# A change to a kernel

A Trainium2 kernel in Tile. Each change is traced through the code before it is run; then its result is given, and at the end why.

## The inputs

From the reference program:

~~~python
D_MODEL = 1024
BATCH = 1
SEQ = 512
DEPTH = 2
D_MIX = D_MODEL
D_GROUP = D_MIX // 4
HY_PROJ = 3 * D_GROUP
HY_SHORT = 3
HY_POS_DIM = 33
HY_FILT_HIDDEN = 64
HY_FAST_DECAY_PCT = 0.3
HY_SLOW_DECAY_PCT = 1.5
HY_DECAY_TARGET = 1e-2
M_HEADS = 4
M_HEADDIM = D_GROUP // M_HEADS
M_STATE = 64
M_GROUPS = 2
M_CONV = 5
M_CHUNK = 128
M_XBC = D_GROUP + 2 * M_GROUPS * M_STATE
M_PROJ = D_GROUP + M_XBC + 2 * M_HEADS
A_HEADS = 4
A_HEADDIM = D_GROUP // A_HEADS
A_PATTERNS = ((128, 1), (512, 4), (2048, 16))
A_PROJ = 3 * D_GROUP
N_BUCKETS = 32
MAX_DISTANCE = 1024
H_HEADS = 4
H_EXPAND = D_GROUP // H_HEADS
H_HEADDIM = D_GROUP // H_HEADS
H_CHUNK = 32
H_PROJ = 5 * D_GROUP
N_IN = HY_PROJ + M_PROJ + A_PROJ + H_PROJ
N_EXPERTS = 16
EC_CAPACITY = 2
D_FF_EXPERT = 1024
EPS = 1e-6
F32 = jnp.float32
kernel_name = "hybrid_parallel_heads_encoder"
~~~

The reference program's inputs, by name, type and shape:

~~~text
x: float32 [1, 512, 1024]
w_in: float32 [2, 1024, 3592]
w_out: float32 [2, 1024, 1024]
norm_mix_w: float32 [2, 1024]
norm_ffn_w: float32 [2, 1024]
hy_conv_w: float32 [2, 3, 768]
hy_pos_w1: float32 [2, 33, 64]
hy_pos_b1: float32 [2, 64]
hy_pos_w2: float32 [2, 64, 64]
hy_pos_b2: float32 [2, 64]
hy_sin_freq: float32 [2, 64]
hy_pos_w3: float32 [2, 64, 512]
hy_filt_bias: float32 [2, 256]
m_conv_w: float32 [2, 5, 512]
m_conv_b: float32 [2, 512]
m_dt_bias: float32 [2, 2, 4]
m_A_log: float32 [2, 2, 4]
m_D: float32 [2, 4]
m_norm_w: float32 [2, 256]
rel_bias: float32 [32, 4]
hg_lb: float32 [2, 2, 256]
hg_norm_w: float32 [2, 64]
router_w: float32 [2, 1024, 16]
moe_w_gate: float32 [2, 16, 1024, 1024]
moe_w_up: float32 [2, 16, 1024, 1024]
moe_w_down: float32 [2, 16, 1024, 1024]
final_norm_w: float32 [1024]
~~~

## The kernel

This version passes the check below. Parts that the changes do not touch are left out, as marked.

~~~python
import math
from contextlib import ExitStack
import numpy as np
import concourse.bass as bass
import concourse.tile as tile
from concourse import mybir
from concourse._compat import with_exitstack
F32 = mybir.dt.float32
F32R = mybir.dt.float32r
BF = mybir.dt.bfloat16
I32 = mybir.dt.int32
U8 = mybir.dt.uint8
AF = mybir.ActivationFunctionType
ALU = mybir.AluOpType
AX = mybir.AxisListType
PSUM = bass.MemoryType.PSUM
P = 128
D = 1024
L = 512
NL = 2
NE = 16
EPS = 1e-6
KEY = 2.0 ** 100
TIE = 2.0 ** -60
FLOOR = -41.0
# ... lines 26 to 28 left out
C_ID, C_LE, C_GE, C_IOTA, C_N = 0, 128, 256, 384, 448
def shape_constants():
# ... lines 31 to 37 left out
    same = (p[:, None] // 32) == (p[None, :] // 32)
# ... lines 39 to 47 left out
    tk = 2.0 * np.pi * eo[:, None] * f[None, :] / (2 * L)
    kdft = (np.stack([np.cos(tk), np.sin(tk)]) * (2.0 / (2 * L))).astype(f32)
    t = np.linspace(0.0, 1.0, L, dtype=f32)[:, None]
    ang_pos = (f32(2.0 * math.pi) * np.arange(L, dtype=f32) / f32(L)).astype(f32)
    bands = np.linspace(1e-4, 15, 16, dtype=f32)
    ang = (ang_pos[:, None] * bands[None, :]).astype(f32)
    z = np.concatenate([t, np.cos(ang), -np.sin(ang)], axis=-1).astype(f32)
    lo = math.log(1e-2) / 1.5
    hi = math.log(1e-2) / 0.3
    deltas = np.abs(np.linspace(lo, hi, 256, dtype=f32))
    decay = np.exp(-t * deltas[None, :]).astype(f32)[eo]
    d = np.arange(511, -512, -1)
    n = np.abs(d)
    nf = np.maximum(n, 1).astype(f32)
    large = 8 + (np.log(nf / f32(8)) / f32(math.log(128.0)) * f32(8)).astype(np.int32)
    bucket = (d > 0) * 16 + np.where(n < 8, n, np.minimum(large, 15))
    mult = (n <= 64).astype(int) + ((n <= 256) & (n % 4 == 0)) + (n % 16 == 0)
    oh = np.zeros((33, 1024), f32)
    oh[bucket, np.arange(1023)] = 1.0
    oh[32, :1023] = np.where(mult > 0, np.log(np.maximum(mult, 1)), -1e30)
    return {
        "c_pack": c, "c_hmask": m, "c_dft": dft, "c_idft": idft, "c_kdft": kdft,
        "c_zT": np.ascontiguousarray(z.T), "c_decay": decay, "c_bucket": oh,
    }
NN, NB, NW, NS, NG, NEP, NPA = 9, 13, 2, 3, 9, 2, 3
CONSTS = ["c_pack", "c_hmask", "c_dft", "c_idft", "c_kdft", "c_zT", "c_decay", "c_bucket"]
SCALE = ((0, 0, 0, 0), (1, 0, 1, 0))
@with_exitstack
def encoder(ctx: ExitStack, tc: tile.TileContext, d, out, dbg=None, stages=None, nlayers=NL):
    nc = tc.nc
    V, A, G, T, SY = nc.vector, nc.scalar, nc.gpsimd, nc.tensor, nc.sync
    stages = stages or {"hyena", "mamba", "attn", "hgrn", "moe"}
    cp = ctx.enter_context(tc.tile_pool(name="cp", bufs=1))
    slots = {"H": (12, 4096), "N": (NN, 4096), "B": (NB, 4096), "W": (NW, 8192), "S": (NS, 8448),
             "G": (NG, 2048), "E": (NEP, 2048)}
    pools = {k: ctx.enter_context(tc.tile_pool(name="p" + k, bufs=n)) for k, (n, _) in slots.items()}
    sm = ctx.enter_context(tc.tile_pool(name="sm", bufs=2))
    psa = ctx.enter_context(tc.tile_pool(name="psa", bufs=NPA, space=PSUM))
    psb = ctx.enter_context(tc.tile_pool(name="psb", bufs=8 - NPA, space=PSUM))
    dp = ctx.enter_context(tc.tile_pool(name="dp", bufs=1, space=bass.MemoryType.DRAM))
    cnt = [0]
    made = {}
    def nm(s):
        cnt[0] += 1
        return f"{s}_{cnt[0]}"
    def tagged(pool, tag, shape, dt, name, **kw):
        t = pool.tile([P] + list(shape), dt, tag=tag, name=nm(name), **kw)
        made[t.name] = tag
        return t
    def tl(tag, shape, name, dt=F32):
        return tagged(pools[tag], tag, shape, dt, name)
    def small(shape, name, dt=F32, bufs=1):
        return tagged(sm, "s_" + name, shape, dt, name, bufs=bufs)
    def bank_a(name):
        return tagged(psa, "a", [512], F32, name)
    def bank_b(name):
        return tagged(psb, "b", [512], F32, name)
    def page(shape, name, dt=F32):
        return tl("G", shape, name, dt)
    def no_sync(ins, after, reason):
        tc.add_manual_dep(ins, after.name, mybir.DependencyInfo(
            mybir.DependencyClass.NoSync, mybir.DependencyReason.DATA), reason=reason)
    def slots_in_order():
        last, seen = {}, set()
        for ins in list(nc.cur_bb.bb.instructions):
            for o in ins.outs:
                ap = getattr(o, "bass_ap", None)
                n = ap.tensor.name if ap is not None else None
                if n in made and n not in seen:
                    seen.add(n)
                    tag = made[n]
                    if tag in last and last[tag] is not ins:
                        no_sync(ins, last[tag], "slots in program order")
                    last[tag] = ins
    def act_set(name, after=None):
        p = tc.keep_in_program_order(A.preload_act_table_set(name))
        if after is not None:
            no_sync(p.ins, after.ins, "after the functions of another set")
    def load(dst, src):
        tc.keep_in_program_order(A.dma_start(dst, src))
    LNEXP = "natural_log_exp_and_others"
    def show(name, ap):
        if dbg and name in dbg:
            SY.dma_start(dbg[name], ap)
    X = [tl("H", [D], "x") for _ in range(4)]
    xr = d["x"].rearrange("b (t p) d -> p (b t) d", p=P)
    pk = cp.tile([P, C_N], F32, name="pk")
    nmix = cp.tile([P, NL, 8], F32, name="nmix")
    for t in range(4):
        SY.dma_start(X[t], xr[:, t, :])
        if t == 0:
            A.dma_start(pk, d["c_pack"])
        if t == 1:
            A.dma_start(nmix, d["norm_mix_w"].rearrange("l (j p) -> p l j", p=P))
    def xrow(t):
        return X[t]
# ... lines 144 to 146 left out
    ones = cp.tile([P, 1], F32, name="ones")
    V.memset(ones, 1.0)
    eps = cp.tile([P, 1], F32, name="eps")
    V.memset(eps, EPS)
    ones_b = cp.tile([P, 1], BF, name="ones_b")
    V.memset(ones_b, 1.0)
    id_b = cp.tile([P, P], BF, name="id_b")
    V.tensor_copy(id_b, ident)
    id3 = cp.tile([P, 32], BF, name="id3")
    for i in range(3):
        V.tensor_copy(id3[32 * i:32 * i + 32], ident[32 * i:32 * i + 32, 32 * i:32 * i + 32])
    neg_b = cp.tile([P, 2, P], BF, name="neg_b")
    for i in range(2):
        V.tensor_scalar(neg_b[:, i], tri[i], -1.0, 1e30, op0=ALU.add, op1=ALU.mult)
    tie = cp.tile([P, 896], BF, name="tie")
# ... lines 162 to 164 left out
    hmask = cp.tile([P, 2, P], U8, name="hmask")
# ... lines 166 to 168 left out
    def param_columns(l):
        rows = page([P], "prow")
        ld = SY.dma_start
        def put(r, ap, n):
            ld(rows[r:r + n, :], ap)
        put(R_NMIX, d["norm_mix_w"][l].rearrange("(j p) -> j p", p=P), 8)
        put(R_HCW, d["hy_conv_w"][l].rearrange("k (j p) -> (k j) p", p=P), 18)
# ... lines 176 to 178 left out
        put(R_LB, d["hg_lb"].rearrange("l e (j p) -> (l e j) p", p=P), 8)
        ld(rows[R_HGN:R_HGN + 1, :].rearrange("o (h c) -> o h c", h=2),
           d["hg_norm_w"][l:l + 1, None, :].to_broadcast([1, 2, 64]))
        for r, n in ((R_FRQ, "hy_sin_freq"), (R_B1, "hy_pos_b1"), (R_B2, "hy_pos_b2")):
            put(r, d[n].rearrange("l c -> (l c)")[None, :], 1)
        put(R_NFFN, d["norm_ffn_w"][l].rearrange("(j p) -> j p", p=P), 8)
        ps = bank_b("prT")
        T.transpose(ps[:, :R_N], rows[:R_N, :], ident[:R_N, :R_N])
        cols = cp.tile([P, R_N], F32, name=f"cols{l}")
        V.tensor_copy(cols, ps[:, :R_N])
        return cols
    def lower_bounds(cols):
        c0, c1 = cols[:, R_LB:R_LB + 4], cols[:, R_LB + 4:R_LB + 8]
        m = small([4], "lb_m")
        e = small([2, 4], "lb_e")
# ... lines 194 to 199 left out
        V.reciprocal(s, s)
        V.tensor_mul(e, e, s[:, None, :].to_broadcast([P, 2, 4]))
        lb = cp.tile([P, 4], F32, name="lb1")
        V.tensor_add(lb, e[:, 0], e[:, 1])
        V.tensor_sub(lb, lb, e[:, 0])
        ln1m = cp.tile([P, 4], F32, name="ln1m")
        V.tensor_scalar(ln1m, lb, -1.0, 1.0, op0=ALU.mult, op1=ALU.add)
        V.tensor_scalar_max(ln1m, ln1m, 2.0 ** -60)
        A.activation(ln1m, ln1m, AF.Ln)
        return lb, ln1m
    def rsqrt(dst, ss, n, name):
        w = ss.shape[-1]
        v = small([w], f"rv{w}", bufs=2)
        t = small([w], f"rt{w}", bufs=2)
        A.activation(t, ss, AF.Ln, scale=1.0 / n, bias=eps)
        root = A.activation(dst, t, AF.Exp, scale=-0.5)
        V.tensor_scalar(v, ss, -0.5 / n, -0.5 * EPS, op0=ALU.mult, op1=ALU.add)
        V.tensor_mul(t, dst, dst)
        V.tensor_mul(t, t, v)
        V.scalar_tensor_tensor(dst, t, 1.5, dst, op0=ALU.add, op1=ALU.mult)
        return root
    def squares(ss, x, junk):
        for n in range(2):
            c = slice(n * 512, (n + 1) * 512)
            A.activation(junk[:, c], x[:, c], AF.Square, accum_out=ss[:, n:n + 1])
    def row_rstd(ss, name):
        n = ss.shape[1]
        r = small([n], "rr" + name, bufs=4)
        V.tensor_add(ss[:, :, 0], ss[:, :, 0], ss[:, :, 1])
        rsqrt(r, ss[:, :, 0], D, name)
        return r
    def norm_T(l, rows):
        hl = [[tl("H", [2, L], "hT", F32R) for _ in range(4)] for _ in range(2)]
        def scaled(q):
            xs = [tl("B", [D], "xn") for _ in range(2)]
            ss = small([2, 2], "ssmix", bufs=2)
            for i in range(2):
                next(rows, None)
                squares(ss[:, i], xrow(2 * q + i), xs[i])
            r = row_rstd(ss, "mix")
            for i in range(2):
                if SCALE[l][2 * q + i]:
                    G.tensor_scalar(xs[i], xrow(2 * q + i), r[:, i:i + 1], 0.0, op0=ALU.mult, op1=ALU.add)
                else:
                    A.activation(xs[i], xrow(2 * q + i), AF.Copy, scale=r[:, i:i + 1])
            return xs
        def turned(q, xs):
            for k in range(8):
                if k % 2 == 0:
                    ps = bank_b("xT")
                for i, xn in enumerate(xs):
                    o = (2 * (k % 2) + i) * P
                    T.transpose(ps[:, o:o + P], xn[:, k * P:(k + 1) * P], ident)
                src = ps[:, (k % 2) * 256:(k % 2) * 256 + 256]
                w = nmix[:, l, k:k + 1]
                h, o = (hl[i][k // 2][:, k % 2, q * 256:(q + 1) * 256] for i in range(2))
                A.activation(h, src, AF.Copy, scale=w)
                V.scalar_tensor_tensor(o, src, w, h.bitcast(F32), op0=ALU.mult, op1=ALU.subtract)
        xs = scaled(0)
        if l == 0:
            turned(0, xs)
        ys = scaled(1)
        if l > 0:
            turned(0, xs)
        turned(1, ys)
        return ([hl[0][k // 2][:, k % 2] for k in range(8)], [hl[1][k // 2][:, k % 2] for k in range(8)])
    def split(raw, dst_hi, dst_lo, pool=False):
        if pool:
            A.activation(dst_hi, raw, AF.Copy)
            G.tensor_sub(dst_lo, raw, dst_hi.bitcast(F32))
        else:
            G.tensor_scalar(dst_hi, raw, 1.0, 0.0, op0=ALU.mult, op1=ALU.add)
            (G if pool is None else V).tensor_sub(dst_lo, raw, dst_hi.bitcast(F32))
    def w_raw(l, c0, n):
        raw = tl("W", [8, n], "wraw")
        SY.dma_start(raw, d["w_in"][l][:, c0:c0 + n].rearrange("(k p) c -> p k c", p=P))
        return raw
    def proj_cm(hT, raw, c, pool=False):
        H, Lo = hT
        w = tl("S", [2, 8, P], "whl", F32R)
        split(raw[:, :, c:c + P], w[:, 0], w[:, 1], pool)
        ps = bank_a("pcm")
        for k in range(8):
            T.matmul(ps, w[:, 0, k, :], H[k], start=(k == 0), stop=False)
            T.matmul(ps, w[:, 0, k, :], Lo[k], start=False, stop=False)
            T.matmul(ps, w[:, 1, k, :], H[k], start=False, stop=(k == 7))
        return ps
    def proj_tm(l, hT, pieces, use, pool=False, wdt=None):
        H, Lo = hT
        n = sum(w for _, w in pieces)
        ws = [tl("S", [2, 4, n], "wtm", F32R) for _ in range(2)]
        o = 0
        for c0, w in pieces:
            raw = w_raw(l, c0, w) if w > 8 else wdt
            for q in range(2):
                split(raw[:, 4 * q:4 * q + 4], ws[q][:, 0, :, o:o + w], ws[q][:, 1, :, o:o + w], pool)
            o += w
        for t in range(4):
            ps = bank_a("ptm")
            dst = ps[:, :n]
            for k in range(8):
                h, g = H[k][:, t * P:(t + 1) * P], Lo[k][:, t * P:(t + 1) * P]
                w = ws[k // 4]
                T.matmul(dst, h, w[:, 0, k % 4], start=(k == 0), stop=False)
                T.matmul(dst, h, w[:, 1, k % 4], start=False, stop=False)
                T.matmul(dst, g, w[:, 0, k % 4], start=False, stop=(k == 7))
            use(t, ps)
            yield 2.6
    def run(*gens):
        for g in gens:
            for _ in g:
                pass
    def weave(*streams):
        at = [0.0] * len(streams)
        live = set(range(len(streams)))
        while live:
            i = min(live, key=lambda j: at[j] / streams[j][0])
            w = next(streams[i][1], None)
            if w is None:
                live.discard(i)
            else:
                at[i] += w
    def chain(*gens):
        for g in gens:
            yield from g
    def silu_inplace(x, e, dst):
        A.activation(e, x, AF.Exp, scale=-1.0)
        A.activation(e, e, AF.Ln, bias=1.0)
        A.activation(e, e, AF.Exp, scale=-1.0)
        V.tensor_mul(dst, x, e)
    MIX = {}
    def mix_tile(m):
        MIX[m] = (tl("B", [2, L], "mxh", F32R), tl("B", [2, L], "mxl", F32R))
    def mix_put(m, i, src, w=None):
        h, o = MIX[m][0][:, i], MIX[m][1][:, i]
        if w is None:
            G.tensor_scalar(h, src, 1.0, 0.0, op0=ALU.mult, op1=ALU.add)
            V.tensor_sub(o, src, h.bitcast(F32))
        else:
            A.activation(h, src, AF.Copy, scale=w)
            V.scalar_tensor_tensor(o, src, w, h.bitcast(F32), op0=ALU.mult, op1=ALU.subtract)
    def sin_reduced(y):
        k = page([L], "sink")
        V.tensor_scalar(k, y, 1.0 / (2 * math.pi), 12582912.0, op0=ALU.mult, op1=ALU.add)
        V.tensor_scalar(k, k, 12582912.0, None, op0=ALU.subtract)
        c1 = float(np.float32(6.28125))
        c2 = float(np.float32(2 * math.pi - 6.28125))
        c3 = float(np.float32(2 * math.pi - c1 - c2))
        for c in (c1, c2, c3):
            V.scalar_tensor_tensor(y, k, -c, y, op0=ALU.mult, op1=ALU.add)
        pi = float(np.nextafter(np.float32(math.pi), np.float32(0)))
        V.tensor_scalar(y, y, -pi, pi, op0=ALU.max, op1=ALU.min)
        return A.activation(y, y, AF.Sin)
    def filter_steps(cols, spec):
        zT = page([L], "zT")
        load(zT[:33], d["c_zT"])
        ws = page([L], "fws")
        w3 = page([L], "fw3")
        fb = page([NL, 256], "ffb")
        for l in range(NL):
            c = slice(64 * l, 64 * l + 64)
            load(ws[:33, c], d["hy_pos_w1"][l])
            load(ws[c, 128:192], d["hy_pos_w2"][l])
            load(w3[c], d["hy_pos_w3"][l])
            load(fb[0:1, l], d["hy_filt_bias"][l:l + 1])
        dec = tl("B", [4, 256], "dec")
        SY.dma_start(dec, d["c_decay"].rearrange("(t p) c -> p t c", p=P))
        kt = [tl("B", [4, 256], "kt") for _ in range(2)]
        for i in range(2):
            SY.dma_start(kt[i], d["c_kdft"][i].rearrange("(t p) f -> p t f", p=P))
        h = None
        for i in range(2):
            y = page([L], "fy")
            if i == 0:
                ps = bank_b("fh")
                T.matmul(ps, ws[:33, 0:128], zT[:33], start=True, stop=True)
                pss = [ps, ps]
            else:
                pss = [bank_b("fh") for _ in range(NL)]
                for l in range(NL):
                    c = slice(64 * l, 64 * l + 64)
                    T.matmul(pss[l][c], ws[c, 128:192], h[c], start=True, stop=True)
            b = R_B1 + i
            for l in range(NL):
                c = slice(64 * l, 64 * l + 64)
                V.tensor_scalar(y[c], pss[l][c], cols[c, b:b + 1], cols[c, R_FRQ:R_FRQ + 1],
                                op0=ALU.add, op1=ALU.mult)
            sin = sin_reduced(y)
            h = y
            yield 4
        act_set(LNEXP, sin)
        scr = dp.tile([2, P, 1024], F32, name="spec_scr")
        for l in range(NL):
            hl = h[64 * l:64 * l + 64]
            ab = [tl("B", [2, 2, 256], "fab") for _ in range(2)]
            for t in range(4):
                ps = bank_b("f3")
                T.matmul(ps, hl[:, (t % 2) * 256 + t // 2:(t % 2) * 256 + 256:2], w3[64 * l:64 * l + 64],
                         start=True, stop=True)
                hh = page([2, 256], "fhh")
                V.tensor_mul(hh, ps.rearrange("p (a c) -> p a c", a=2),
                             dec[:, t, None, :].to_broadcast([P, 2, 256]))
                if t == 0:
                    V.memset(hh[0:1, 1], 0.0)
                    V.tensor_add(hh[0:1, 0], hh[0:1, 0], fb[0:1, l])
                V.tensor_add(ab[t // 2][:, t % 2, 0], hh[:, 0], hh[:, 1])
                V.tensor_sub(ab[t // 2][:, t % 2, 1], hh[:, 1], hh[:, 0])
                if t % 2:
                    yield 2
            for f in range(2):
                sp = tl("N" if l == 0 else "B", [2, 2, 256], "spec")
                pe = []
                for par in range(2):
                    ps = bank_b("fk")
                    for i in range(2):
                        for t in range(2):
                            T.matmul(ps[:, i * 256:(i + 1) * 256], kt[i][:, 2 * par + t, f * P:(f + 1) * P],
                                     ab[par][:, t, i], start=(t == 0), stop=(t == 1))
                    pe.append(ps.rearrange("p (a c) -> p a c", a=2))
                od = page([2, 256], "fod")
                A.activation(od, pe[1], AF.Copy)
                V.tensor_add(sp[:, 0], pe[0], od)
                V.tensor_sub(sp[:, 1, 0], pe[0][:, 0], od[:, 0])
                V.tensor_sub(sp[:, 1, 1], od[:, 1], pe[0][:, 1])
                if l == 0:
                    spec[f] = sp
                else:
                    load(scr[f], sp.rearrange("p m i c -> p (m i c)"))
                yield 4
        spec["scr"] = scr
    def hyena_conv(hT, raw, c, ct, cols, u):
        ps = proj_cm(hT, raw, c)
        def w(k):
            i = R_HCW + k * 6 + ct
            return cols[:, i:i + 1]
        A.activation(u, ps, AF.Copy, scale=w(1))
        V.scalar_tensor_tensor(u[:, 1:], ps[:, :L - 1], w(0), u[:, 1:], op0=ALU.mult, op1=ALU.add)
        V.scalar_tensor_tensor(u[:, :L - 1], ps[:, 1:], w(2), u[:, :L - 1], op0=ALU.mult, op1=ALU.add)
        return u
    def hyena_proj(l, hT, cols, st):
        raw1 = w_raw(l, HY0 + 256, 256)
        raw2 = w_raw(l, HY0 + 512, 256)
        uT = tl("N", [4, 256], "uT")
        def turn(c, a):
            ps = bank_a("uTp")
            for t in range(4):
                T.transpose(ps[:, t * P:(t + 1) * P], a[:, (t % 2) * 256 + t // 2:(t % 2) * 256 + 256:2], ident)
            A.activation(uT[:, :, c * P:(c + 1) * P], ps.rearrange("p (t c) -> p t c", t=4), AF.Copy)
        m = []
        for c in range(2):
            a = hyena_conv(hT, raw1, c * P, 2 + c, cols, tl("E", [L], "hu"))
            yield 5.1
            b = hyena_conv(hT, raw2, c * P, 4 + c, cols, tl("E", [L], "hu"))
            m.append(page([L], "hm"))
            G.tensor_mul(m[c], a, b)
            yield 5.1
        raw0 = w_raw(l, HY0, 256)
        x0 = tl("N", [2, L], "hx0")
        for c in range(2):
            hyena_conv(hT, raw0, c * P, c, cols, x0[:, c])
            turn(c, m[c])
            yield 6.0
        st[:] = uT, x0
    def hyena(l, st, spec):
        uT, x0 = st
        ct = [tl("B", [4, 256], "dft") for _ in range(2)]
        it = [tl("B", [2, L], "idft") for _ in range(2)]
        for i in range(2):
            SY.dma_start(ct[i], d["c_dft"][i].rearrange("(t p) f -> p t f", p=P))
        for i in range(2):
            SY.dma_start(it[i], d["c_idft"][i].rearrange("(f p) t -> p f t", p=P))
        zs = []
        for f in range(2):
            z = tl("B", [2, 2, 256], "hz")
            zs.append(z)
            pe = []
            for par in range(2):
                ps = bank_b("hU")
                for i in range(2):
                    for t in range(2):
                        T.matmul(ps[:, i * 256:(i + 1) * 256], ct[i][:, 2 * par + t, f * P:(f + 1) * P],
                                 uT[:, 2 * par + t], start=(t == 0), stop=(t == 1))
                pe.append(ps.rearrange("p (a c) -> p a c", a=2))
            od = page([2, 256], "hod")
            A.activation(od, pe[1], AF.Copy)
            u = [page([2, 256], "hu0"), page([2, 256], "hu1")]
            V.tensor_add(u[0], pe[0], od)
            V.tensor_sub(u[1], pe[0], od)
            m = [page([2, 256], "hm0"), page([2, 256], "hm1")]
            for q in range(2):
                V.tensor_mul(m[q], u[q][:, ::-1, :], spec[f][:, q, 1, None, :].to_broadcast([P, 2, 256]))
                G.tensor_mul(u[q], u[q], spec[f][:, q, 0, None, :].to_broadcast([P, 2, 256]))
            V.tensor_add(u[0][:, 0], u[0][:, 0], m[0][:, 0])
            V.tensor_sub(u[0][:, 1], u[0][:, 1], m[0][:, 1])
            V.tensor_sub(u[1][:, 0], u[1][:, 0], m[1][:, 0])
            V.tensor_add(u[1][:, 1], u[1][:, 1], m[1][:, 1])
            V.tensor_add(z[:, 0], u[0], u[1])
            V.tensor_sub(z[:, 1], u[0], u[1])
            yield 10
        mix_tile(0)
        for c in range(2):
            ps = bank_b("hy")
            for par in range(2):
                for f in range(2):
                    for i in range(2):
                        T.matmul(ps[:, par * 256:(par + 1) * 256], zs[f][:, par, i, c * P:(c + 1) * P],
                                 it[i][:, f, par * 256:(par + 1) * 256],
                                 start=(f == 0 and i == 0), stop=(f == 1 and i == 1))
            xv = x0[:, c].rearrange("p (s e) -> p e s", e=2)
            V.tensor_mul(xv, xv, ps.rearrange("p (e s) -> p e s", e=2))
            mix_put(0, c, x0[:, c])
            yield 4
    def mamba_consts(l):
        bc = cp.tile([P, 20], F32, name=f"mbc{l}")
        load(bc[:, 0:8], d["m_dt_bias"][l].rearrange("e h -> (e h)").partition_broadcast(P))
        load(bc[:, 8:16], d["m_A_log"][l].rearrange("e h -> (e h)").partition_broadcast(P))
        load(bc[:, 16:20], d["m_D"][l].partition_broadcast(P))
        A.activation(bc[:, 8:16], bc[:, 8:16], AF.Exp)
        V.tensor_scalar(bc[:, 8:16], bc[:, 8:16], -1.0, None, op0=ALU.mult)
        return bc
    def mamba_proj(l, hT, cols, st):
        zt = tl("N", [4, 256], "mz")
        pack = tl("B", [576], "mpack")
        wdt = pack[:, 0:64].rearrange("p (k c) -> p k c", k=8)
        SY.dma_start(wdt, d["w_in"][l][:, MD0:MD0 + 8].rearrange("(k p) c -> p k c", p=P))
        def use(t, ps):
            V.tensor_scalar_max(zt[:, t], ps[:, :256], FLOOR)
            V.tensor_copy(pack[:, 64 + 8 * t:72 + 8 * t], ps[:, 256:264])
        xbc = []
        for ct in (2, 3, 0, 1):
            if ct % 2 == 0:
                raw = w_raw(l, MX0 + ct * P, 256)
                ub = tl("N", [2, L], "mu")
            ps = proj_cm(hT, raw, (ct % 2) * P)
            u = ub[:, ct % 2]
            def w(k):
                i = R_MCW + k * 4 + ct
                return cols[:, i:i + 1]
            A.activation(u, ps, AF.Identity, scale=w(2), bias=cols[:, R_MCB + ct:R_MCB + ct + 1])
            for k in (0, 1, 3, 4):
                s = k - 2
                o = slice(max(0, -s), L - max(0, s))
                i = slice(max(0, s), L - max(0, -s))
                V.scalar_tensor_tensor(u[:, o], ps[:, i], w(k), u[:, o], op0=ALU.mult, op1=ALU.add)
            V.tensor_scalar_max(u, u, FLOOR)
            e = tl("E", [L], "me")
            silu_inplace(u, e, u)
            xbc.append(u)
            yield 5.1
        yield from proj_tm(l, hT, [(MZ0, 256), (MD0, 8)], use, wdt=wdt)
        st[:] = zt, pack, xbc
    def mamba(l, st, bc, cols):
        zt, pack, (Bc, Cc, x0, x1) = st
        W8 = [P, 4, 8]
        dtr, dt, lndt, dA, e1, u1, lu, bs, ea, wde = (
            pack[:, 64 + 32 * i:96 + 32 * i].rearrange("p (t c) -> p t c", t=4) for i in range(10))
        cum = pack[:, 384:448].rearrange("p (a t c) -> p a t c", a=2, t=4)
        dec = pack[:, 448:464].rearrange("p (t e h) -> p t e h", t=4, e=2)
        parts = pack[:, 464:512].bitcast(BF).rearrange("p (m c) -> p m c", m=3)
        V.tensor_add(dtr, dtr, bc[:, None, 0:8].to_broadcast(W8))
        V.scalar_tensor_tensor(e1, dtr, -1.0, dtr, op0=ALU.mult, op1=ALU.max)
        A.activation(e1, e1, AF.Exp, scale=-1.0)
        V.tensor_scalar(u1, e1, 1.0, None, op0=ALU.add)
# ... lines 563 to 568 left out
        V.scalar_tensor_tensor(dt, dtr, 0.0, lu, op0=ALU.max, op1=ALU.add)
        V.tensor_mul(dA, dt, bc[:, None, 8:16].to_broadcast(W8))
        V.tensor_scalar_max(lndt, dt, 1e-19)
        A.activation(lndt, lndt, AF.Ln)
# ... lines 573 to 575 left out
        for e in range(2):
            T.matmul(pcv[:, 0, :, 4 * e:4 * e + 4], tri[e], dA[:, :, 4 * e:4 * e + 4], start=True, stop=True)
        T.matmul(pcv[:, 1], ones.to_broadcast([P, P]), dA, start=True, stop=True)
        V.tensor_copy(cum, pcv)
        rest = u1.rearrange("p t c -> p (t c)")
# ... lines 581 to 594 left out
        for g in range(2):
            s = slice(64 * g, 64 * g + 64)
            A.activation(dec[s], cum[s, 1].rearrange("p t (e h) -> p t e h", e=2)[:, :, :, 2 * g:2 * g + 2], AF.Exp)
        xt = tl("B", [4, 256], "mxt")
        xtok = [xt[:, t] for t in range(4)]
        bt = page([4, P], "mbt")
        for h, dst in ((0, xt[:, 0:2]), (1, xt[:, 2:4])):
            ps = bank_b("mxT")
            for q in range(2):
                for c, xx in enumerate((x0, x1)):
                    T.transpose(ps[:, q * 256 + c * P:q * 256 + (c + 1) * P],
                                xx[:, (2 * h + q) * P:(2 * h + q + 1) * P], ident)
            A.activation(dst, ps.rearrange("p (t c) -> p t c", t=2), AF.Copy)
        ps = bank_b("mbT")
        for t in range(4):
# ... lines 610 to 650 left out
        y = tl("B", [4, 256], "my")
        def rows(t):
            ws = []
            for e in range(2):
# ... lines 655 to 713 left out
    def attn_table():
# ... lines 715 to 721 left out
        scr = dp.tile([4, 1024], F32, name="scr")
# ... lines 723 to 728 left out
    def attn_proj(l, hT, st):
        half = (slice(0, 64), slice(64, 128))
        raw = w_raw(l, AQ0, 256)
        QS = []
        for i in range(2):
            ps = proj_cm(hT, raw, i * P)
            qs = tl("N", [2, L], "aqs", F32R)
            for h in range(2):
                a, b = half[h], half[1 - h]
                A.activation(qs[a, h], ps[a], AF.Copy, scale=0.125)
                V.scalar_tensor_tensor(qs[b, h], ps[a], 0.125, qs[a, h].bitcast(F32),
                                       op0=ALU.mult, op1=ALU.subtract)
            QS.append(qs)
            yield 5.1
        raw = w_raw(l, AQ0 + 256, 256)
        KS = []
        for i in range(2):
            ps = proj_cm(hT, raw, i * P)
            kh, kl = (tl("N", [2, L], "aks", F32R) for _ in range(2))
            for h in range(2):
                a, b = half[h], half[1 - h]
                A.activation(kh[a, h], ps[a], AF.Copy)
                V.tensor_sub(kl[a, h], ps[a], kh[a, h].bitcast(F32))
                G.tensor_copy(kh[b, h], kh[a, h])
                G.tensor_copy(kl[b, h], kl[a, h])
            KS.append((kh, kl))
            yield 5.1
        v = tl("N", [4, 256], "av")
        def use(t, ps):
            V.tensor_copy(v[:, t], ps[:, :256])
        yield from proj_tm(l, hT, [(AQ0 + 512, 256)], use)
        st[:] = QS, KS, v
    def attn(l, st, scr, ahead=2):
        q, k, v = st
        mix_tile(2)
# ... lines 764 to 781 left out
        def turn(i, b, h, lg):
            pt = bank_b("apT")
            for c in range(4):
                T.transpose(pt[:, c * P:(c + 1) * P], lg[:, c * P:(c + 1) * P], ident)
            PT[h] = page([4, P], "aPT")
            src = pt.rearrange("p (c q) -> p c q", c=4)
            A.activation(PT[h][:, 0:2], src[:, 0:2], AF.Copy)
            V.tensor_copy(PT[h][:, 2:4], src[:, 2:4])
        def weigh(i, b):
            if b == 0:
                po[i] = bank_a("apv")
            for c in range(4):
                for g in range(2):
                    T.matmul(po[i][64 * g:64 * g + 64, b * P:(b + 1) * P],
                             v[:, c, (2 * i + g) * 64:(2 * i + g + 1) * 64], PT[g][:, c],
                             start=(c == 0), stop=(c == 3))
        def factors(i):
            V.reciprocal(den[i], den[i])
            dn = page([4, 2, 64], "adn")
            V.tensor_copy(dn, den[i][:, :, :, None].to_broadcast([P, 4, 2, 64]))
            pr = bank_b("aden")
            for b in range(4):
                T.transpose(pr[:, b * P:(b + 1) * P], dn[:, b].rearrange("p h c -> p (h c)"), ident)
            rs = page([L], "ars")
            A.activation(rs, pr, AF.Copy)
            return rs
        def values(i, rs):
            V.tensor_mul(rs, rs, po[i])
            mix_put(2, i, rs)
        todo = [(i, b, h) for i in range(2) for b in range(4) for h in range(2)]
        lgs = {}
        for n in range(len(todo) + ahead):
# ... lines 814 to 825 left out
            yield 2
    def hgrn_proj(l, hT, st):
        v = tl("N", [4, 256], "gv")
        yield from proj_tm(l, hT, [(HG0 + 768, 256)], lambda t, ps: A.activation(v[:, t], ps[:, :256], AF.Copy), None)
        f = []
        for e in range(2):
            raw = w_raw(l, HG0 + 256 * (e + 1), 256)
            t = tl("N", [2, L], "gf")
            for c in range(2):
                V.tensor_scalar_max(t[:, c], proj_cm(hT, raw, c * P), FLOOR)
                yield 5.1
            f.append(t)
        raw = w_raw(l, HG0, 256)
        q = tl("N", [2, L], "gq")
        for c in range(2):
            e = tl("E", [L], "ge")
            V.tensor_scalar_max(q[:, c], proj_cm(hT, raw, c * P), FLOOR)
            silu_inplace(q[:, c], e, q[:, c])
            yield 5.1
        g = tl("N", [4, 256], "gg")
        yield from proj_tm(l, hT, [(HG0 + 1024, 256)], lambda t, ps: V.tensor_scalar_max(g[:, t], ps[:, :256], FLOOR))
        st[:] = q, f, v, g
    def hgrn_values(v):
        ve = []
        for b in range(4):
            if b % 2 == 0:
                t = tl("B", [2, 4, 2, 64], "gve")
                G.memset(t, 0.0)
            for c in range(4):
                s = slice(32 * c, 32 * c + 32)
                A.activation(t[s, b % 2, :, c % 2], v[s, b].rearrange("p (h c) -> p h c", h=4), AF.Copy)
            ve.append(t[:, b % 2])
        return ve
# ... lines 859 to 906 left out
    def hgrn(l, st, cols, lb):
# ... lines 908 to 916 left out
        for i in range(2):
            qk, qi, bes = yield from hgrn_decay(l, i, q, f, lb, keep)
            R = [tl("B", [64, 16], "gR") for _ in range(2)]
# ... lines 920 to 991 left out
    def out_raw(l, m):
        raw = tl("W", [2, D], "wo")
        SY.dma_start(raw, d["w_out"][l][m * 256:(m + 1) * 256].rearrange("(k p) c -> p k c", p=P))
        return raw
    def out_halves(raw, n):
        w = tl("S", [2, 2, 512], "wos", F32R)
        split(raw[:, :, n * 512:(n + 1) * 512], w[:, 0], w[:, 1])
        return w
    def out_part(t, n, js, W):
        ps = bank_a("po")
        for q, (m, k) in enumerate(js):
            h, o = (MIX[m][i][:, k, t * P:(t + 1) * P] for i in range(2))
            T.matmul(ps, h, W[m][:, 0, k], start=(q == 0), stop=False)
            T.matmul(ps, h, W[m][:, 1, k], start=False, stop=False)
            T.matmul(ps, o, W[m][:, 0, k], start=False, stop=(q == len(js) - 1))
        c = slice(n * 512, (n + 1) * 512)
        V.tensor_add(xrow(t)[:, c], xrow(t)[:, c], ps)
    def out_proj(l, ms):
        raws = {m: out_raw(l, m) for m in ms}
        for n in range(2):
            W = {m: out_halves(raws[m], n) for m in ms}
            for t in range(4):
                out_part(t, n, [(m, k) for m in ms for k in range(2)], W)
                yield 1.28 * len(ms)
    def out_last(l, m, W):
        raw = out_raw(l, m)
        for n in range(2):
            W[n] = {m: out_halves(raw, n)}
        for t in range(4):
            for n in range(2):
                out_part(t, n, [(m, 0)], W[n])
                yield 0.64
    def ffn_consts(l):
        nw = cp.tile([P, 4, 2], F32, name=f"nw{l}")
        load(nw, d["norm_ffn_w"][l].rearrange("(h p j) -> p j h", h=2, j=4))
        rw = cp.tile([P, 8, NE], F32, name=f"rw{l}")
        load(rw, d["router_w"][l].rearrange("(k p) e -> p k e", p=P))
        for k in range(8):
            V.tensor_scalar(rw[:, k], rw[:, k], cols[l][:, R_NFFN + k:R_NFFN + k + 1], None, op0=ALU.mult)
        return nw, rw
    def router(rw, st):
# ... lines 1033 to 1062 left out
        V.reciprocal(den, den)
        V.scalar_tensor_tensor(ra[:, :, 1:], ra[:, :, 1:], KEY, den[:, :, None].to_broadcast([P, 4, NE]),
                               op0=ALU.mult, op1=ALU.mult)
        st.append(ra)
    def ranks(e, ra):
        pr = bank_b("er")
        for t in range(4):
            T.transpose(pr[:, t * P:(t + 1) * P], ra[:, t, 1 + e:2 + e].to_broadcast([P, P]), ident)
        g = [page([2, L], "egt", BF) for _ in range(2)]
        for c in range(4):
# ... lines 1073 to 1082 left out
    def expert_tokens(e, ra, nw, rk, sel):
# ... lines 1084 to 1091 left out
        xe = page([L], "exe")
        A.activation(xe, px, AF.Copy)
        yield
        pt = bank_b("exT")
        for j in range(4):
            T.transpose(pt[:, j * P:(j + 1) * P], xe[:, j::4], ident)
        xeT = page([4, 2, 64], "exT")
        V.tensor_mul(xeT, pt.rearrange("p (j h s) -> p j h s", j=4, h=2), nw[:, :, :, None].to_broadcast([P, 4, 2, 64]))
        o = 64 * (e % 2)
        for t in range(4):
# ... lines 1102 to 1110 left out
    FIRST = ["N"] * 2 + ["B"]
    EARLY = ["N"] * 3 + ["B"] * 6 + ["N"] * (NN - 5) + ["B"] * (NB - 7)
    LATE = ["W"] * NW + ["S"] * NS
    ring = []
    def pieces(l, view):
        spare = []
        for e in range(NE):
            for m in ("gate", "up", "down"):
                rows = d["moe_w_" + m][l, e].rearrange("(h p j) f -> h p j f", h=2, p=P)
                v = view[e, m] = []
                while len(v) < 8:
                    k = len(v)
                    n = 1
                    if spare:
                        t = spare.pop()
                    else:
                        if not ring:
                            ring.extend(FIRST + EARLY + ["H"] * 4 + LATE)
                        tag = ring.pop(0)
                        t = tl(tag, [slots[tag][1] // 4096, D], "we")
                        if t.shape[1] == 2:
                            if k % 4 != 3:
                                n = 2
                            else:
                                spare.append(t[:, 1:])
                    SY.dma_start(t[:, :n], rows[k // 4][:, k % 4:k % 4 + n, :])
                    v.extend(t[:, i] for i in range(n))
                    yield
    def expert_mm(ps, xT, qs):
        for h in range(2):
            for j in range(4):
                for f in range(2):
                    T.matmul(ps[f][64 * f:64 * f + 64], xT[:, j, h], qs[4 * h + j][:, f * 512:(f + 1) * 512],
                             start=(h == 0 and j == 0), stop=(h == 1 and j == 3))
    def moe(l, ra, nw, load_next, view):
        Y, sels = {}, {}
        new = [None]
        def prep(e, rk):
            if e % 2 == 0:
                sels[e // 2] = page([4, P], "esel", F32R)
            return expert_tokens(e, ra, nw, rk, sels[e // 2])
        def combine(i):
# ... lines 1153 to 1155 left out
            ot = page([L], "eot", F32R)
            A.activation(ot, pt, AF.Copy)
            first = new[0] is None
            if first:
                new[0] = [tl("H", [D], "x") for _ in range(4)]
            for t in range(4):
                for n in range(2):
                    c = slice(n * 512, (n + 1) * 512)
                    ps = bank_b("ec")
                    for q in range(2):
                        T.matmul(ps, ot[:, t * P:(t + 1) * P], Y[i][q][n], start=(q == 0), stop=(q == 1))
                    dst = new[0][t][:, c]
                    V.tensor_add(dst, xrow(t)[:, c] if first else dst, ps)
                yield
        ring[:] = LATE + FIRST + ["H"] * 3 + EARLY + LATE
        nxt = prep(0, ranks(0, ra))
        next(nxt)
        nxt = next(nxt)
        for e in range(NE):
            xeT, gate = nxt
            if e + 1 < NE:
                rk = ranks(e + 1, ra)
            while len(view.get((e, "down"), [])) < 8:
                next(load_next)
            pg_ = bank_a("eg")
            expert_mm([pg_] * 2, xeT, view[e, "gate"])
# ... lines 1182 to 1188 left out
            if e + 1 < NE:
                nxt = prep(e + 1, rk)
                next(nxt)
            pt = bank_b("ehT")
            for j in range(4):
                T.transpose(pt[:, j * P:(j + 1) * P], hs[:, j::4], ident)
            hT = page([4, 2, 64], "ehT")
            A.activation(hT, pt.rearrange("p (j h s) -> p j h s", j=4, h=2), AF.Copy)
            if e + 1 < NE:
                nxt = next(nxt)
            py = [bank_a("ey"), bank_b("ey")] if e == NE - 1 else [bank_a("ey")] * 2
            expert_mm(py, hT, view[e, "down"])
            i, o = e // 2, 64 * (e % 2)
            if e % 2 == 0:
                Y[i] = [[page([L], "eY", F32R) for _ in range(2)] for _ in range(2)]
            for n in range(2):
                c, src = slice(64 * n, 64 * n + 64), py[n][64 * n:64 * n + 64]
                hi, lo = (Y[i][q][n][o:o + 64] for q in range(2))
                A.activation(hi, src, AF.Copy, scale=gate[c])
                V.scalar_tensor_tensor(lo, src, gate[c], hi.bitcast(F32), op0=ALU.mult, op1=ALU.subtract)
            if e % 2:
                rows = combine(i)
                if e + 1 < NE:
                    run(rows)
        return new[0], rows
    def final_norm(rows):
        fw = tl("B", [D], "fw")
        SY.dma_start(fw, d["final_norm_w"].partition_broadcast(P))
        for t in range(4):
            next(rows, None)
            o = tl("B", [D], "fo")
            ss = small([1, 2], "ssfin", bufs=4)
            squares(ss[:, 0], xrow(t), o)
            r = row_rstd(ss, "fin")
            n = 512 if t < 3 else D
            V.scalar_tensor_tensor(o[:, :n], xrow(t)[:, :n], r, fw[:, :n], op0=ALU.mult, op1=ALU.mult)
            if n < D:
                A.activation(o[:, n:], xrow(t)[:, n:], AF.Copy, scale=r)
                G.tensor_mul(o[:, n:], o[:, n:], fw[:, n:])
            (SY if t % 2 else A).dma_start(out[:, t * P:(t + 1) * P, :].rearrange("b p d -> p (b d)"), o)
    cols = [None] * NL
    mbc = [None] * NL
    fc = [None] * NL
    rows = iter(())
    spec = {}
    act_set(LNEXP)
    for l in range(nlayers):
        hT = norm_T(l, rows)
        s_h, s_m, s_y, s_a = [], [], [], []
        if l == 0:
            proj = hgrn_proj(l, hT, s_h)
            next(proj)
            cols[0] = param_columns(0)
            cols[1] = param_columns(1)
            lb = lower_bounds(cols[1])
            scr = attn_table()
            for m in range(NL):
                mbc[m] = mamba_consts(m)
                fc[m] = ffn_consts(m)
            weave((32, filter_steps(cols[0], spec)), (50, proj))
        else:
            run(hgrn_proj(l, hT, s_h))
        weave((44, hgrn(l, s_h, cols[l], lb)), (31, mamba_proj(l, hT, cols[l], s_m)))
        show(f"mix3_{l}", MIX[3][0].bitcast(F32))
        weave((35, mamba(l, s_m, mbc[l], cols[l])), (32, hyena_proj(l, hT, cols[l], s_y)))
        show(f"mix1_{l}", MIX[1][0].bitcast(F32))
        if l > 0:
            for f in range(2):
                spec[f] = tl("N", [2, 2, 256], "spec")
                SY.dma_start(spec[f].rearrange("p m i c -> p (m i c)"), spec["scr"][f])
        weave((28, hyena(l, s_y, spec)), (41, chain(out_proj(l, [3]), attn_proj(l, hT, s_a))))
        show(f"mix0_{l}", MIX[0][0].bitcast(F32))
        W = {}
        weave((36, attn(l, s_a, scr)), (25, chain(out_proj(l, [1, 0]), out_last(l, 2, W))))
        show(f"mix2_{l}", MIX[2][0].bitcast(F32))
        view = {}
        load_next = pieces(l, view)
        ring[:] = FIRST + ["H"] * 8 + EARLY
        while ring:
            next(load_next)
        st = []
        route = router(fc[l][1], st)
        for t in range(4):
            for n in range(2):
                out_part(t, n, [(2, 1)], W[n])
            if t:
                next(route)
        run(route)
        for t in range(4):
            show(f"xm{l}_{t}", xrow(t))
        if "moe" in stages:
            ra, = st
            show(f"aff{l}", ra[:, :, 1:])
            X[:], rows = moe(l, ra, fc[l][0], load_next, view)
    final_norm(rows)
    slots_in_order()
_INS = ['x', 'w_in', 'w_out', 'norm_mix_w', 'norm_ffn_w', 'hy_conv_w', 'hy_pos_w1', 'hy_pos_b1',
        'hy_pos_w2', 'hy_pos_b2', 'hy_sin_freq', 'hy_pos_w3', 'hy_filt_bias', 'm_conv_w', 'm_conv_b',
        'm_dt_bias', 'm_A_log', 'm_D', 'm_norm_w', 'rel_bias', 'hg_lb', 'hg_norm_w', 'router_w',
        'moe_w_gate', 'moe_w_up', 'moe_w_down', 'final_norm_w']
_OUTS = [((1, 512, 1024), 'float32')]
def kernel(**inputs):
    import numpy as _np
    import concourse.bacc as _bacc
    import concourse.tile as _tile
    from concourse import mybir as _mybir
    from concourse.bass_utils import run_bass_kernel_spmd as _run
    nc = _bacc.Bacc("TRN2", target_bir_lowering=False, num_devices=1)
    arrays, args = {}, {}
    given = {n: _np.ascontiguousarray(inputs[n]) for n in _INS}
    given.update(shape_constants())
    for name, a in given.items():
        arrays[f"in_{name}_dram"] = a
        args[name] = nc.dram_tensor(f"in_{name}_dram", a.shape, _mybir.dt.from_np(a.dtype), kind="ExternalInput").ap()
    outs = [nc.dram_tensor(f"out_{i}_dram", s, _mybir.dt.from_np(_np.dtype(t)), kind="ExternalOutput").ap()
# ... lines 1304 to 1309 left out
~~~

## The check

Each version is built for the chip and then run in the instruction-level simulator with its race detector on. The run must end, and the outputs must be finite and agree with the reference within bounds. A version can fail by a data race, a semaphore race, a deadlock, NaN or inf, wrong values, a read of memory that it has not written, or a refusal by the build. The simulator fills memory that was never written with NaN and refuses most reads of bytes that still belong to an earlier tile. Tile gives a tile its slot at its first write; tiles of one tag take their slots in the order in which the code first writes them, while other ready work may be reordered; a deadlock over slots is found when the kernel is built.

## Change 1, to the kernel above

~~~diff
--- before.py
+++ after.py
@@ -69,7 +69,7 @@
         "c_pack": c, "c_hmask": m, "c_dft": dft, "c_idft": idft, "c_kdft": kdft,
         "c_zT": np.ascontiguousarray(z.T), "c_decay": decay, "c_bucket": oh,
     }
-NN, NB, NW, NS, NG, NEP, NPA = 9, 13, 2, 3, 9, 2, 3
+NN, NB, NW, NS, NG, NEP, NPA = 10, 13, 2, 3, 8, 1, 3
 CONSTS = ["c_pack", "c_hmask", "c_dft", "c_idft", "c_kdft", "c_zT", "c_decay", "c_bucket"]
 SCALE = ((0, 0, 0, 0), (1, 0, 1, 0))
 @with_exitstack
~~~

### Trace

1. The diff has one hunk, one line. NN goes from 9 to 10, NG from 9 to 8, NEP from 2 to 1; NB, NW, NS and NPA keep their values. Through `slots`, this changes `bufs` of the SBUF pools "pN" (4096 bytes a slot), "pG" (2048) and "pE" (2048). NN also enters `EARLY` as `["N"] * (NN - 5)`. No PSUM bank count changes, since NPA stays 3 and `8 - NPA` stays 5.

2. Space. Does the build run out of SBUF? N grows by 1 * 4096 = 4096 bytes per partition. G shrinks by 1 * 2048 and E by 1 * 2048, together 4096. The sum is unchanged at 0 net, so the allocation fits exactly as before.

3. The weight ring. `FIRST` holds 2 N and 1 B. `EARLY` now holds 3 N, 6 B, NN - 5 = 5 N, and NB - 7 = 6 B. One pass gives 2 + 3 + 5 = 10 N and 1 + 6 + 6 = 13 B, equal to the new NN and to NB. Each N entry is still a [1, D] F32 tile of 4096 bytes: `[slots[tag][1] // 4096, D]` gives 1 for N. The first fill, `ring[:] = FIRST + ["H"] * 8 + EARLY`, takes one more N piece than before, matching the extra slot. The shapes and the indexing of `rows[k // 4][:, k % 4:k % 4 + n, :]` do not depend on NN. The count is consistent.

4. The E tag, first user in program order. `hgrn_proj` makes `e = tl("E", [L], "ge")` for each of two values of c. `silu_inplace` writes e with Exp, rewrites it twice, and its last reader is `V.tensor_mul(dst, x, e)`. At c = 0 the tile takes the single slot; at c = 1 the new tile waits for that multiply, which needs only q[:, 0] and e. One tile is live at a time, so one slot serves. `mamba_proj` with `e = tl("E", [L], "me")` has the same form over four trips: one live, released by its own multiply. These two close, at the price of some overlap. Could they interleave with each other? Each E tile there is used up before the generator's next yield, so no second one is needed.

5. The E tag in `hyena_proj`. The lines are `a = hyena_conv(hT, raw1, c * P, 2 + c, cols, tl("E", [L], "hu"))`, then `yield 5.1`, then `b = hyena_conv(hT, raw2, c * P, 4 + c, cols, tl("E", [L], "hu"))`, then `G.tensor_mul(m[c], a, b)`. Is a finished before b is first written? Run c = 0. Tile a has 512 * 4 = 2048 bytes and fills the only E slot at `A.activation(u, ps, AF.Copy, scale=w(1))`. Two vector operations then add the outer taps. Its last reader is the gpsimd `tensor_mul`, so its release depends on that instruction.

6. Tile b is a separate tile of the same tag. Its first write is the same kind of `A.activation`, and it needs a free E slot. With `bufs` = 1 the only slot belongs to a, which is freed only after `G.tensor_mul(m[0], a, b)`. That multiply reads b, so it cannot run before b's activation. The cycle is: write of b waits for release of a, release of a waits for the multiply, the multiply waits for b.

7. Can anything break the cycle? Both tiles carry tag "E", and the other pools do not lend slots. The extra N slot is no help, because neither operand is an N tile. Reordering other ready work cannot move the multiply ahead of a write it reads. `hyena_proj` is run unconditionally in the layer loop, by `weave((35, mamba(...)), (32, hyena_proj(...)))`, at l = 0. With NEP = 2 the pair fitted exactly, so the former count was the minimum here.

8. G with 8 slots. In the printed part of `hyena`, one f holds od, u0, u1, m0, m1: 5 pages. `filter_steps` holds zT, fws, fw3, ffb, plus y, sink and the earlier h: 7 pages, within 8. At a `moe` step, Y takes 4 pages, esel 1, and others such as xeT and hT join them; parts of `ranks` and `expert_tokens` are left out, as are lines of `moe`, so that total cannot be formed. It may or may not fit, and it comes later in the program than step 6.

9. Weighing. Space and ring counts hold. The E cycle is certain on every schedule, is reached in layer 0, and would be found while slots are assigned at build. The G pressure in `moe` is only possible and would fall in the same class. The forecast is a deadlock over the single E slot at the second "hu" tile.

Verdict before the run: it deadlocks (chance of passing: 2 in 100).

### Result

The version deadlocked.

~~~text
DeadlockException: Deadlock detected!
Tile we_516_3210 (needed by I-3211, InstDMACopy from kernel.py::1136) is waiting for a slot of tag 'H' of pool 'pH' (bufs=12); all of that tag's slots are held by hT_10_130, hT_11_131, hT_12_132, hT_13_133, hT_6_126, hT_7_127, hT_8_128, hT_9_129, x_1_90, x_2_91, x_3_92, x_4_93.
Tile hu_262_1795 (needed by I-1824, InstActivation from kernel.py::435) is waiting for a slot of tag 'E' of pool 'pE' (bufs=1); all of that tag's slots are held by hu_252_1724.
Tile pcm_307_2071 (needed by I-2072, InstMatmult from kernel.py::283) is waiting for a slot of tag 'a' of pool 'psa' (bufs=3); all of that tag's slots are held by pcm_264_1799, pcm_278_1877, pcm_290_1972.
Tile wraw_371_2451 (needed by I-2452, InstDMACopy from kernel.py::275) is waiting for a slot of tag 'W' of pool 'pW' (bufs=2); all of that tag's slots are held by wo_345_2282, wraw_356_2354.
Tile wos_351_2319 (needed by I-2320, InstTensorScalarPtr from kernel.py::271) is waiting for a slot of tag 'S' of pool 'pS' (bufs=3); all of that tag's slots are held by whl_306_2068, whl_317_2152, wos_346_2284.
If the tiles on a line above must be live at the same time, raise bufs= for their tag or give some of them another tag.
  line 1305, in kernel: with _tile.TileContext(nc) as tc:
~~~

## Trying a fix

Steps 5 and 6 already found this fault. The second line of the message is theirs: hu_262_1795, first written at kernel.py::435, waits for tag 'E' (bufs=1), held by hu_252_1724. `NEP` at 1 set it off. The page `m[c]` can take b, needing no second E slot.

~~~diff
--- before.py
+++ after.py
@@ -450,7 +450,7 @@
             a = hyena_conv(hT, raw1, c * P, 2 + c, cols, tl("E", [L], "hu"))
             yield 5.1
-            b = hyena_conv(hT, raw2, c * P, 4 + c, cols, tl("E", [L], "hu"))
             m.append(page([L], "hm"))
-            G.tensor_mul(m[c], a, b)
+            hyena_conv(hT, raw2, c * P, 4 + c, cols, m[c])
+            G.tensor_mul(m[c], a, m[c])
             yield 5.1
         raw0 = w_raw(l, HY0, 256)
~~~

Only a now needs E, and its release no longer waits for another E tile. The product goes elementwise over b in the same page, so values, page count and space stay as they were. The page is taken at b's activation, so a wait for G now also holds a bank of `psa`. The larger risk is G at 8 slots in the partly left-out `mamba` and `moe`, where the count looks tight. Chance of passing: 75 in 100.

The patched version passed the check.

The run confirms that one E slot suffices once b uses the page `m[c]`. It also confirms that 8 G slots fit this build, so the doubt about `mamba` and `moe` did not come true. The patched version was not run on a chip.

The patch cures the fault for the check and keeps all three new counts. It gives up a little freedom: the page is held from b's activation.

The forecast's "Only a now needs E" holds inside `hyena_proj`; "ge" and "me" use E too. They need one slot at a time, and no other printed pair wants mending.

## Why change 1 failed

The rule that decides the case comes from the message: tiles of one tag that must be live at the same time need as many slots. Which tiles must be live together comes from the code.

The same `hyena_proj` lines stand in the passing kernel, where two E slots of 2048 bytes protected them. `NEP` at 1 took one away, and step 6's order of releases then has no way out.

On a chip. The build stops while the instructions are being ordered, so no program exists and nothing reaches a chip.

The trace in hindsight. Steps 5 and 6 decided it, and they hold. Step 8 is false at "plus y, sink and the earlier h: 7 pages". `zT` is last read by the matmul at i = 0, before the first y is written. The earlier h is last read by the matmuls at i = 1, before the second y is written. The most that must be live together is 5: fws, fw3, ffb, fy and sink in the first trip.

Step 8 also overcounts at "one f holds od, u0, u1, m0, m1: 5 pages". One f makes 5, but `od` is last read by `V.tensor_sub(u[1], pe[0], od)`, before m0 is first written, so at most 4 of them must be live together.

Recounted and right: the net change of 0 bytes and the 10 N and 13 B ring entries. Step 8 left `moe` open because lines are left out. The patched version keeps 8 G slots and passed, so they are enough there.

To carry over. When a change lowers the `bufs` of a tag, find the points where several tiles of that tag must be live at once, such as an instruction that reads two of them. The tag needs at least as many slots as the most tiles that must be live together, even when total bytes are unchanged.
